# A change to a kernel

A Trainium2 kernel in Tile. Each change is traced through the code before it is run; then its result is given, and at the end why.

## The inputs

From the reference program:

~~~python
D_MODEL = 1024
BATCH = 1
SEQ = 128
DEPTH = 2
DEC_BATCH = 1
DEC_SEQ = 256
PAST_LEN = 128
GRID_W = 64
N_AB = (DEPTH + 1) // 2
N_CD = DEPTH // 2
EPS = 1e-6
NEG_INF = -1e30
S5_WIDTH = D_MODEL // 2
S5_GROUP = 16
S5_GROUPS = S5_WIDTH // S5_GROUP
S5_STATE = 64
S5_DIR_PARAMS = ('s5_lam_re', 's5_lam_im', 's5_log_dt', 's5_b_re', 's5_b_im', 's5_c_re', 's5_c_im')
GDN_DK = 128
GDN_DV = 128
GDN_HEADS = D_MODEL // 256
GDN_WIDTH = GDN_HEADS * GDN_DV
GDN_CHUNK = 64
SHORT_CONV = 3
HEAD_DIM = 64
C_HEADS = 8
C_KV_HEADS = 2
C_GROUP = C_HEADS // C_KV_HEADS
WINDOW = 128
Q_BLOCK = 128
D_HEADS = 4
D_VDIM = 2 * HEAD_DIM
ATTN_SCALE = HEAD_DIM ** -0.5
ROPE_THETA = 10000.0
D_FF = 2816
FFN_CONV = 3
MIX_WIDTH = S5_WIDTH + GDN_WIDTH
AB_SPLITS = [S5_WIDTH, S5_WIDTH + 3 * GDN_WIDTH, S5_WIDTH + 4 * GDN_WIDTH, S5_WIDTH + 4 * GDN_WIDTH + 2 * GDN_HEADS]
AB_IN = S5_WIDTH + 4 * GDN_WIDTH + 4 * GDN_HEADS
C_Q = C_HEADS * HEAD_DIM
C_KV = C_KV_HEADS * HEAD_DIM
~~~

The reference program's inputs, by name, type and shape:

~~~text
x_prompt: float32 [1, 128, 1024]
x_sample: float32 [1, 256, 1024]
c: float32 [1, 1024]
state_s5_re: float32 [1, 1, 2, 32, 64]
state_s5_im: float32 [1, 1, 2, 32, 64]
state_gdn: float32 [1, 1, 2, 4, 128, 128]
cache_c_k: float32 [1, 1, 128, 2, 64]
cache_c_v: float32 [1, 1, 128, 2, 64]
cache_d_k: float32 [1, 1, 128, 4, 2, 64]
cache_d_v: float32 [1, 1, 128, 4, 128]
c_ctx: float32 [1024]
w_mod: float32 [2, 1024, 6144]
b_mod: float32 [2, 6144]
norm1_g: float32 [2, 1024]
norm2_g: float32 [2, 1024]
w_in_ab: float32 [1, 1024, 2576]
w_out_ab: float32 [1, 1024, 1024]
s5_lam_re: float32 [1, 2, 32, 64]
s5_lam_im: float32 [1, 2, 32, 64]
s5_log_dt: float32 [1, 2, 32]
s5_b_re: float32 [1, 2, 32, 64, 16]
s5_b_im: float32 [1, 2, 32, 64, 16]
s5_c_re: float32 [1, 2, 32, 16, 64]
s5_c_im: float32 [1, 2, 32, 16, 64]
s5_d: float32 [1, 512]
s5_w_glu: float32 [1, 512, 512]
s5_b_glu: float32 [1, 512]
gdn_conv_w: float32 [1, 3, 1536]
gdn_a_log: float32 [1, 2, 4]
gdn_dt_bias: float32 [1, 2, 4]
gdn_norm_g: float32 [1, 128]
w_in_cd: float32 [1, 1024, 2304]
w_out_cd: float32 [1, 1024, 1024]
c_qn: float32 [1, 64]
c_kn: float32 [1, 64]
c_sink: float32 [1, 8]
d_qn: float32 [1, 64]
d_kn: float32 [1, 64]
d_lq1: float32 [1, 64]
d_lk1: float32 [1, 64]
d_lq2: float32 [1, 64]
d_lk2: float32 [1, 64]
d_subln: float32 [1, 128]
ffn_up: float32 [2, 1024, 5632]
ffn_conv_w: float32 [2, 3, 2816]
ffn_conv_b: float32 [2, 2816]
ffn_down: float32 [2, 2816, 1024]
~~~

## The kernel

This version passes the check below. Parts that the changes do not touch are left out, as marked.

~~~python
import heapq
import math
from contextlib import ExitStack, contextmanager
from itertools import chain
import numpy as np
import concourse.bass as bass
import concourse.tile as tile
from concourse import mybir
from concourse._compat import with_exitstack
F32 = mybir.dt.float32
F32R = mybir.dt.float32r
I32 = mybir.dt.int32
AF = mybir.ActivationFunctionType
ALU = mybir.AluOpType
AX = mybir.AxisListType
PSUM = bass.MemoryType.PSUM
DRAM = bass.MemoryType.DRAM
P = 128
D = 1024
KD = D // P
NCTX = 128
NLAT = 256
T = NCTX + NLAT
EPS = 1e-6
FF = 2816
KF = FF // P
SEGS = ((0, 0, NCTX), (1, NCTX, T))
QC = 4
NCH = T // QC
NCC = NCTX // QC
NLC = NLAT // QC
NG = 32
NCOL = NCH + 3
AB_BANKS = ("mod", "g1", "g1", "g3", "g3", "g2")
CD_BANKS = ("sc", "sc", "mm", "mm", "mm", "pt", "pt", "po")
MAGIC = 12582912.0
TWO_PI_DOWN = float(np.nextafter(np.float32(2 * math.pi), np.float32(0)))
INV_2PI = float(np.float32(1.0 / (2 * math.pi)))
LAM_INIT = 0.8 - 0.6 * math.exp(-0.3 * 1)
def _offsets(table):
    out, at = {}, 0
    for name, width in table:
        out[name] = (at, width)
        at += width
    return out, at
CST_FIRST = [
    ("nidx", QC + 1), ("one", 1), ("pih", 1), ("comb", 8), ("tstep", NCOL), ("zmask", NCOL), ("ident", 128),
    ("b16", 128),
]
CST_COLS = CST_FIRST + [
    ("ui", 128), ("li", 128), ("us", 128), ("ls", 128), ("nd", 128), ("b32", 128), ("b64", 128),
    ("o16", 128), ("o32", 128), ("o64", 128), ("par", 8), ("npar", 8), ("ind", 16), ("dinit", 32),
    ("wm0", 128), ("wm1", 128), ("rcos", 2 * 32), ("rsin", 2 * 32),
]
CST, NCST = _offsets(CST_COLS)
NCST_FIRST = sum(w for _, w in CST_FIRST)
SML_FIRST = [("cT", 16), ("lamre", 32), ("lamim", 32), ("logdt", 32), ("bmod0", 48), ("n1g", 16)]
SML_COLS = SML_FIRST + [
# ... lines 59 to 63 left out
SML, NSML = _offsets(SML_COLS)
NSML_FIRST = sum(w for _, w in SML_FIRST)
def _consts():
    c = {}
    i = np.arange(P)
    c["ident"] = np.eye(P)
    c["ui"] = i[:, None] <= i[None, :]
    c["li"] = i[:, None] >= i[None, :]
# ... lines 72 to 75 left out
        same = (i[:, None] // b) == (i[None, :] // b)
        c[f"b{b}"] = same
        c[f"o{b}"] = ((i[:, None] // (2 * b)) == (i[None, :] // (2 * b))) & ~same
    par = np.zeros((P, 8))
    for n, b in enumerate((16, 32, 64)):
        par[:, 2 * n] = (i // b) % 2 == 0
        par[:, 2 * n + 1] = (i // b) % 2 == 1
    c["par"] = par
    c["npar"] = -par
    c["nidx"] = np.broadcast_to(np.arange(QC + 1), (P, QC + 1))
    seq = lambda n: np.concatenate([[0], np.arange(n)])
    given = lambda n: np.concatenate([[0], np.ones(n)])
    for name, f in (("tstep", seq), ("zmask", given)):
        fwd, bwd = np.concatenate([f(NCC), f(NLC), [0]]), np.concatenate([f(NLC), f(NCC), [0]])[::-1]
        c[name] = np.concatenate([np.broadcast_to(fwd, (64, NCOL)), np.broadcast_to(bwd, (64, NCOL))])
    c["ind"] = (i[:, None] % 16) == np.arange(16)[None, :]
    dinit = np.zeros((P, 2, 16))
    for p in range(P):
        dinit[p, 0, p % 16] = 1
        dinit[p, 1, 15 - p % 16] = 1
    c["dinit"] = dinit.reshape(P, 32)
    c["wm0"] = np.where(i[None, :] <= i[:, None], 0.0, -1e30)
    c["wm1"] = np.where(i[:, None] <= i[None, :], 0.0, -1e30)
    comb = np.zeros((P, 8))
    for r in range(32):
        comb[32 * (r // 8) + r % 8, r % 8] = 1
    c["comb"] = comb
    c["one"] = np.ones((P, 1))
    c["pih"] = np.full((P, 1), math.pi / 2)
    quarter = 16
    inv = 10000.0 ** (-np.arange(quarter) / quarter)
    tok = np.arange(NLAT)
    rc, rs = np.zeros((P, 2, 2, 16)), np.zeros((P, 2, 2, 16))
    for tt in range(2):
        t = tok[tt * P:(tt + 1) * P]
        for half, pos in ((0, t // 64), (1, t % 64)):
            ang = pos[:, None].astype(np.float64) * inv[None, :]
            rc[:, tt, half], rs[:, tt, half] = np.cos(ang), np.sin(ang)
    c["rcos"], c["rsin"] = rc.reshape(P, 64), rs.reshape(P, 64)
    out = np.zeros((P, NCST), np.float32)
    for name, (at, w) in CST.items():
        out[:, at:at + w] = c[name]
    return out
def _tile_w(w, width):
    k, n = w.shape
    return np.ascontiguousarray(w.reshape(k // P, P, n // width, width).transpose(2, 1, 0, 3))
def prep(inp):
    a = {k: np.asarray(v) for k, v in inp.items()}
    o = {}
    x = np.concatenate([a["x_prompt"][0], a["x_sample"][0]], axis=0)
    o["xT"] = np.ascontiguousarray(x.T.reshape(KD, P, T).transpose(1, 0, 2))
    s = {}
# ... lines 128 to 151 left out
    for name, (at, w) in SML.items():
# ... lines 153 to 170 left out
    for at, width in ((0, 512), (512, 256), (1280, 512), (768, 512), (1792, 512)):
# ... lines 172 to 190 left out
class Trunk:
    def __init__(self, ctx, tc, I, O):
        self.ctx, self.tc, self.nc, self.I, self.O = ctx, tc, tc.nc, I, O
        self.tiles = {}
        nc = self.nc
        self.cp = ctx.enter_context(tc.tile_pool(name="cp", bufs=1))
        self.wp = ctx.enter_context(tc.tile_pool(name="wp", bufs=3))
# ... lines 198 to 200 left out
        self.cst = self.cp.tile([P, NCST], F32, name="cst")
        self.sml = self.cp.tile([P, NSML], F32, name="sml")
# ... lines 203 to 205 left out
    def c(self, name):
        at, w = CST[name]
        return self.cst[:, at:at + w]
    def s(self, name):
        at, w = SML[name]
        return self.sml[:, at:at + w]
    def uid(self, base):
        self.n += 1
        return f"{base}_{self.n}"
    def t(self, pool, shape, tag, dt=F32, bufs=None):
        bufs = bufs or pool.bufs
        name = self.uid(tag)
        self.tiles[name] = (pool.name, tag, bufs, self.n)
        return pool.tile(list(shape), dt, tag=tag, name=name, bufs=bufs)
    @contextmanager
    def banks(self, name, **tags):
        with self.tc.tile_pool(name=name, bufs=1, reuse_waits="tile", space=PSUM) as self.ps:
            self.pb = tags
            yield
    def bank(self, tag, shape=(P, T)):
        return self.t(self.ps, shape, tag, bufs=self.pb[tag])
    def mm(self, shape=(P, T)):
        return self.bank("mm", shape)
    def load_unit(self, src, cols=1024):
        nc = self.nc
        raw = self.t(self.wp, [P, 1024], "raw", bufs=3)
        nc.sync.dma_start(raw[:, :cols], src)
        wh = self.t(self.wp, [P, 1024], "wh", F32R, bufs=4)
        wl = self.t(self.wp, [P, 1024], "wl", F32R, bufs=4)
        nc.scalar.copy(wh[:, :cols], raw[:, :cols])
        nc.vector.tensor_sub(wl[:, :cols], raw[:, :cols], wh[:, :cols].bitcast(F32))
        return wh, wl
    def rsqrt(self, pool, y, v, tag):
        nc = self.nc
        shape = list(v.shape)
        h = self.t(pool, shape, tag + "h", I32)
        a = self.t(pool, shape, tag + "a")
        nc.vector.tensor_scalar(h, v.bitcast(I32), 1, None, ALU.logical_shift_right)
        nc.vector.tensor_scalar(y.bitcast(I32), h, -1, 0x5F3759DF, ALU.mult, ALU.add)
        for _ in range(3):
            nc.vector.tensor_mul(a, y, y)
            nc.vector.scalar_tensor_tensor(a, a, -0.5, v, ALU.mult, ALU.mult)
            nc.vector.scalar_tensor_tensor(y, a, 1.5, y, ALU.add, ALU.mult)
    def exp(self, pool, out, x, tag):
# ... lines 250 to 265 left out
        v.scalar_tensor_tensor(out, p, 1.0, ni.bitcast(F32), ALU.add, ALU.mult)
    def sub_round(self, pool, x, tag):
        v = self.nc.vector
        n = self.t(pool, list(x.shape), tag)
        v.tensor_scalar(n, x, MAGIC, MAGIC, ALU.add, ALU.subtract)
        v.tensor_sub(x, x, n)
    def s5_setup(self, keep, pool):
        nc, v, t = self.nc, self.nc.vector, self.t
        I = self.I
        S = self.S = {}
# ... lines 276 to 281 left out
        sh = [P, NG]
# ... lines 283 to 293 left out
        nidx = self.c("nidx")
# ... lines 295 to 299 left out
        ph = t(pool, [P, NG, QC], "s5ph")
        sn = t(pool, [P, NG, QC], "s5sn")
        cs = t(pool, [P, NG, QC], "s5cs")
# ... lines 303 to 328 left out
        tmp = t(pool, [P, NG, 16], "s5tb")
# ... lines 330 to 332 left out
        fib = fi.unsqueeze(2).to_broadcast([P, NG, 16])
        for out, sep, p0, p1, op in ((S["br"], Br, br, bi, ALU.subtract), (S["bi"], Bi, bi, br, ALU.add)):
            v.tensor_mul(out, frb, p0)
            v.tensor_mul(tmp, fib, p1)
            v.tensor_tensor(out, out, tmp, op)
            for d, sl in halves:
                nc.scalar.mul(sep[sl, :, d, :], out[sl], 1.0 if sep is Br else -1.0)
        for name in ("car", "cai", "bar", "bsn"):
            S[name] = t(keep, [P, NG, QC], "s5" + name)
        for d, sl in halves:
            o = (lambda ap: ap[sl]) if d == 0 else (lambda ap: ap[sl, :, ::-1])
            v.tensor_mul(o(S["car"]), mn[sl, :, 1:], cs[sl])
            v.tensor_mul(o(S["cai"]), mn[sl, :, 1:], sn[sl])
            v.tensor_mul(o(S["bar"]), mn[sl, :, QC - 1::-1], cs[sl])
            v.tensor_mul(o(S["bsn"]), mn[sl, :, QC - 1::-1], sn[sl])
        S["mq"] = mq = t(keep, sh, "s5mq")
        v.tensor_copy(mq, mn[:, :, QC])
        fq = t(pool, sh, "s5fq")
        v.tensor_scalar(fq, f1, float(QC), None, ALU.mult)
        self.sub_round(pool, fq, "s5rn")
        S["fh"], S["fl"] = fh, fl = t(keep, sh, "s5fh"), t(keep, sh, "s5fl")
        v.tensor_scalar(fh, fq, 24.0, 24.0, ALU.add, ALU.subtract)
        v.tensor_sub(fl, fq, fh)
        S["cN"], S["sN"] = t(keep, sh, "s5cN"), t(keep, sh, "s5sN")
        q = t(pool, sh, "s5qN")
        v.tensor_scalar(q, fh, float(NCC), None, ALU.mult)
        self.sub_round(pool, q, "s5rn")
        v.scalar_tensor_tensor(q, fl, float(NCC), q, ALU.mult, ALU.add)
        self.sub_round(pool, q, "s5rn")
        self.sincos(S["sN"], S["cN"], q)
        S["last_r"], S["last_i"] = t(keep, sh, "s5lr"), t(keep, sh, "s5li")
        S["kd"] = t(self.dp, [2, 16, 16, 2 * QC - 1, 16], "s5kd")
        S["tp"] = t(keep, [P, 16, 64], "s5tp")
    def sincos(self, sn, cs, ph):
        nc = self.nc
        nc.scalar.activation(sn, ph, AF.Sin, scale=TWO_PI_DOWN)
        nc.vector.scalar_tensor_tensor(ph, ph, -1.0, ph, ALU.mult, ALU.min)
        nc.scalar.activation(cs, ph, AF.Sin, scale=TWO_PI_DOWN, bias=self.c("pih"))
    def s5_prod(self, eng, o, out, x0, k0, x1, k1, op, tmp):
        gs = slice(8 * o, 8 * o + 8)
        sh4 = [P, 8, QC, 16]
        b = lambda ap: ap[:, gs].unsqueeze(2).to_broadcast(sh4)
        k = lambda ap: ap[:, gs].unsqueeze(3).to_broadcast(sh4)
        r = lambda ap: ap.rearrange("p g (j c) -> p g j c", j=QC)
        eng.tensor_tensor(r(out), b(x0), k(k0), ALU.mult)
        eng.tensor_tensor(r(tmp), b(x1), k(k1), ALU.mult)
        eng.tensor_tensor(out, out, tmp, op)
    def s5_tables(self, pool, tmp, o):
        nc, v, t, S = self.nc, self.nc.vector, self.t, self.S
        ident = self.c("ident")
        R = S["R"][o]
        gs = slice(8 * o, 8 * o + 8)
        sh = [P, 8, NCOL]
        step = self.c("tstep").unsqueeze(1).to_broadcast(sh)
        R["sn"] = t(pool, sh, "s5Rs", bufs=2)
        R["cs"] = t(pool, sh, "s5Rc", bufs=2)
        ph = R["cs"]
        v.tensor_mul(ph, S["fh"][:, gs].unsqueeze(2).to_broadcast(sh), step)
        self.sub_round(tmp, ph, "s5rr")
        q = t(tmp, sh, "s5rr")
        v.tensor_mul(q, S["fl"][:, gs].unsqueeze(2).to_broadcast(sh), step)
        v.tensor_add(ph, ph, q)
        self.sub_round(tmp, ph, "s5rr")
        self.sincos(R["sn"], R["cs"], ph)
        R["dec"] = t(pool, sh, "s5dec")
        v.tensor_mul(R["dec"], S["mq"][:, gs].unsqueeze(2).to_broadcast(sh),
                             self.c("zmask").unsqueeze(1).to_broadcast(sh))
        R["bt_r"] = t(pool, [P, 4, P], "s5btr", bufs=2)
        R["bt_i"] = t(pool, [P, 4, P], "s5bti", bufs=2)
        tv = t(tmp, [P, 8, 64], "s5rr")
        for key, x0, k0, x1, k1, op in (("bt_r", "br", "bar", "bi", "bsn", ALU.add),
                                        ("bt_i", "bi", "bar", "br", "bsn", ALU.subtract)):
            ba = t(tmp, [P, 8, 64], "s5tb")
            self.s5_prod(v, o, ba, S[x0], S[k0], S[x1], S[k1], op, tv)
            pt = self.bank("mod", [P, 4, P])
            for g in range(4):
                nc.tensor.transpose(pt[:, g, :], ba[:, 2 * g:2 * g + 2, :].rearrange("p g n -> p (g n)"), ident)
            nc.scalar.copy(R[key], pt)
        return R
    def s5_taps(self, keep, pool, o):
        nc, v, t, S = self.nc, self.nc.vector, self.t, self.S
        ident = self.c("ident")
        R = S.setdefault("R", {})[o] = {}
        gs = slice(8 * o, 8 * o + 8)
        R["ca_r"] = t(keep, [P, 8, 64], "s5car_", bufs=4)
        R["ca_i"] = t(keep, [P, 8, 64], "s5cai_", bufs=4)
        tg = t(pool, [P, 8, 64], "s5tg")
        self.s5_prod(v, o, R["ca_r"], S["cr"], S["car"], S["ci"], S["cai"], ALU.subtract, tg)
        tg = t(pool, [P, 8, 64], "s5tb")
        self.s5_prod(v, o, R["ca_i"], S["ci"], S["car"], S["cr"], S["cai"], ALU.add, tg)
        pk = self.mm([P, 4, 32])
        for g in range(8):
            gg = 8 * o + g
            h = 64 * (g % 2)
            for n, (ca, B) in enumerate((("ca_r", "Br"), ("ca_i", "Bi"))):
                nc.tensor.matmul(pk[h:h + 64, g // 2, :], R[ca][:, g, :], S[B][:, gg].rearrange("p d c -> p (d c)"),
                                 start=n == 0, stop=n == 1)
        kt = t(pool, [P, 2, 4, 16], "s5kt")
        nc.scalar.copy(kt, pk.rearrange("p g (d c) -> p d g c", d=2))
        p0 = self.mm([P, P])
        byp = []
        for name in ("br", "cr", "bi", "ci"):
            byp.append(t(pool, [P, P], "s5p" + name))
            nc.scalar.mul(byp[-1].rearrange("p (g q c) -> p q g c", g=2, q=4),
                          S[name][:, gs].rearrange("p (q g) c -> p q g c", g=2), -1.0 if name == "ci" else 1.0)
        nc.tensor.matmul(p0, byp[0], byp[1], start=True, stop=False)
        nc.tensor.matmul(p0, byp[2], byp[3], start=False, stop=True)
        k0 = t(pool, [P, P], "s5k0")
        v.tensor_mul(k0, p0, self.c("b16"))
        pt = self.mm([64, 2, P])
        for d in range(2):
            nc.tensor.transpose(pt[:, d, :], kt[:, d].rearrange("p g c -> p (g c)"), ident)
        ka = t(pool, [64, 2, 2 * QC - 1, 16], "s5ka")
        pr = pt.rearrange("p d (g j c) -> p d g j c", g=2, j=QC)
        nc.scalar.copy(ka[:, :, 0:QC - 1], pr[:, 1, :, 1:QC, :])
        nc.scalar.copy(ka[:, :, QC:], pr[:, 0, :, 0:QC - 1, :])
        for g in range(2):
            v.tensor_reduce(ka[:, g, QC - 1], k0[64 * g:64 * g + 64].rearrange("p (g c) -> p c g", g=8), AX.X, ALU.add)
            nc.sync.dma_start(S["kd"][g, 4 * o:4 * o + 4].rearrange("q c s e -> (q c) s e"), ka[:, g])
    def s5_toeplitz(self):
        S = self.S
        kd = S["kd"].rearrange("g q c s e -> g c q (s e)")
        for g in range(2):
            for j in range(QC):
                at = 64 * g + 16 * j
                self.nc.sync.dma_start(S["tp"][at:at + 16], kd[g][:, :, (QC - 1 - j) * 16:(QC - 1 - j) * 16 + 64])
    def s5_inputs(self, pool, uT):
        nc, t = self.nc, self.t
        ident = self.c("ident")
        um = t(pool, [NCH, 4, 2, QC, 16], "s5um")
        pu = self.bank("su", [NCH, QC, P])
        for j in range(QC):
            nc.tensor.transpose(pu[:, j, :], uT[:, j::QC], ident)
        for g in range(2):
            nc.scalar.copy(um[:, :, g].rearrange("k q j c -> k j q c"),
                           pu.rearrange("k j (q g c) -> k j g q c", q=4, g=2)[:, :, g])
        pU = self.bank("su", [P, 4, NCH])
        for q in range(4):
            nc.tensor.transpose(pU[:, q, :], um[:, q].rearrange("k g j c -> k (g j c)"), ident[0:NCH, 0:NCH])
        U = t(pool, [P, 4, NCOL], "s5U", bufs=4)
        nc.gpsimd.memset(U[:, :, 0:NCC + 2:NCC + 1], 0.0)
        nc.gpsimd.memset(U[:, :, NCOL - 1], 0.0)
        nc.scalar.copy(U[:, :, 1:NCC + 1], pU[:, :, 0:NCC])
        nc.scalar.copy(U[:, :, NCC + 2:NCOL - 1], pU[:, :, NCC:])
        return U
    def s5_octet(self, pool, o, uT, U, R):
        nc, v, t, S = self.nc, self.nc.vector, self.t, self.S
        ident = self.c("ident")
        gs = slice(8 * o, 8 * o + 8)
        f, b = slice(0, 64), slice(64, 128)
        sh = [P, 8, NCOL]
        xr, xi = (t(pool, sh, n, bufs=2) for n in ("s5A", "s5B"))
        hs = [P, 4, NCOL]
        for e in range(2):
            h = slice(64 * e, 64 * e + 64)
            sr, si = self.mm(hs), self.mm(hs)
            for out, key in ((sr, "bt_r"), (si, "bt_i")):
                for q in range(4):
                    nc.tensor.matmul(out[:, q, :], R[key][h, q, :], U[h, q, :], start=True, stop=True)
            cs, sn = R["cs"][:, e::2], R["sn"][:, e::2]
            for out, x0, x1, op in ((xr[:, e::2], sr, si, ALU.add), (xi[:, e::2], si, sr, ALU.subtract)):
                tmp = t(pool, hs, "s5C", bufs=1)
                v.tensor_mul(out, x0, cs)
                v.tensor_mul(tmp, x1, sn)
                v.tensor_tensor(out, out, tmp, op)
        for x_, st in ((xr, "st_re"), (xi, "st_im")):
            nc.scalar.copy(x_[f, :, NCC + 1], self.s(st)[f, gs])
            nc.scalar.copy(x_[b, :, NCOL - 1], self.s(st)[b, gs])
        G = []
        N = 8 * NCOL
        flat = lambda ap: ap.rearrange("p g k -> p (g k)")
        for x_, name, last in ((xr, "s5gr", "last_r"), (xi, "s5gi", "last_i")):
            g_ = t(pool, [P, N + 2], name)
            v.tensor_tensor_scan(g_[f, 2:N + 2], flat(R["dec"])[f], flat(x_)[f], 0.0, ALU.mult, ALU.add)
            v.tensor_tensor_scan(g_[b, N - 1::-1], flat(R["dec"])[b, ::-1], flat(x_)[b, ::-1], 0.0, ALU.mult, ALU.add)
            g_ = g_[:, 1:N + 1].rearrange("p (g k) -> p g k", g=8)
            nc.scalar.copy(S[last][f, gs], g_[f, :, NCC + 1])
            nc.scalar.copy(S[last][b, gs], g_[b, :, 0])
            G.append(g_[:, :, 1:NCOL - 1])
        cs, sn = R["cs"][:, :, 1:NCOL - 1], R["sn"][:, :, 1:NCOL - 1]
        terms = []
        for n, (x, k, mat) in enumerate(((G[0], cs, "ca_r"), (G[1], cs, "ca_i"), (G[1], sn, "ca_r"),
                                         (G[0], sn, "ca_i"))):
            y = t(pool, [P, 8, NCH + 1], ("s5A", "s5B")[n % 2], bufs=2)
            if n:
                v.scalar_tensor_tensor(y, x, -1.0, k, ALU.mult, ALU.mult)
            else:
                v.tensor_mul(y, x, k)
            terms.append((y, R[mat]))
        pY = self.bank("sy", [P, 4, NCH + 1])
        for q in range(4):
            for h in (f, b):
                nc.tensor.matmul(pY[h, q, :], S["tp"][h, 4 * o + q, :], U[h, q, 1:NCOL - 1], start=True, stop=False)
            for n, (y, mat) in enumerate(terms):
                for e, h in enumerate((f, b)):
                    nc.tensor.matmul(pY[h, q, :], mat[:, 2 * q + e, :], y[:, 2 * q + e, :], start=False, stop=n == 3)
        ys = t(pool, [P, 4, NCH], "gth", bufs=2)
        nc.scalar.copy(ys[:, :, 0:NCC], pY[:, :, 0:NCC])
        nc.scalar.copy(ys[:, :, NCC:], pY[:, :, NCC + 1:])
        pt = self.bank("su", [NCH, 4, P])
        for q in range(4):
            nc.tensor.transpose(pt[:, q, :], ys[:, q, :], ident)
        ym = t(pool, [NCH, QC, 4, 2, 16], "s5um")
        for g in range(2):
            nc.scalar.copy(ym[:, :, :, g].rearrange("k j q c -> k q j c"),
                           pt.rearrange("k q (g j c) -> k q g j c", g=2, j=QC)[:, :, g])
        pz = self.bank("su", [P, NCH, QC])
        for j in range(QC):
            nc.tensor.transpose(pz[:, :, j], ym[:, j].rearrange("k q g c -> k (q g c)"), ident[0:NCH, 0:NCH])
        v.scalar_tensor_tensor(uT, uT, self.s("s5d")[:, o:o + 1], pz.rearrange("p k j -> p (k j)"),
                               ALU.mult, ALU.add)
    def s5_states(self, pool):
        nc, t, S = self.nc, self.t, self.S
        eng = nc.vector
        for name, sign, x0, x1 in (("new_re", ALU.subtract, "cN", "sN"), ("new_im", ALU.add, "sN", "cN")):
            a, b = t(pool, [P, NG], "s5fa", bufs=2), t(pool, [P, NG], "s5fb", bufs=2)
            eng.tensor_mul(a, S["last_r"], S[x0])
            eng.tensor_mul(b, S["last_i"], S[x1])
            eng.tensor_tensor(a, a, b, sign)
            nc.sync.dma_start(self.O[name], a)
    def gdn_setup(self, pool):
        nc, t = self.nc, self.t
        self.gn05 = t(pool, [P, 1], "gn05")
        nc.vector.tensor_scalar(self.gn05, self.s("gng"), 0.5, None, ALU.mult)
    def gdn_gates(self, keep, pool, ab):
        nc, v, t = self.nc, self.nc.vector, self.t
        sh = [P, 3, 8]
# ... lines 560 to 584 left out
        self.beta = beta = t(keep, sh, "gbeta")
        nc.scalar.activation(beta, ab[:, :, 8:16], AF.Tanh, scale=0.5)
        v.tensor_scalar(beta, beta, 0.5, 0.5, ALU.mult, ALU.add)
        ps = self.bank("su", [P, 3, 3, 8])
# ... lines 589 to 593 left out
        self.E = E = t(keep, [P, 3, 3, 8], "gE")
# ... lines 595 to 597 left out
    def conv_silu2(self, pool, x, w):
        nc, v, t = self.nc, self.nc.vector, self.t
        y = t(pool, [P, T], "gcv", bufs=2)
        nc.scalar.activation(y, x, AF.Copy, scale=w[:, 1:2])
        for _, a, b in SEGS:
            v.scalar_tensor_tensor(y[:, a + 1:b], x[:, a:b - 1], w[:, 0:1], y[:, a + 1:b], ALU.mult, ALU.add)
            v.scalar_tensor_tensor(y[:, a:b - 1], x[:, a + 1:b], w[:, 2:3], y[:, a:b - 1], ALU.mult, ALU.add)
        nc.scalar.activation(x, y, AF.Tanh, scale=0.5)
        v.scalar_tensor_tensor(x, x, 1.0, y, ALU.add, ALU.mult)
    def gdn_inputs(self, keep, pool, tmp, pk, pq, pv, pz):
        nc, t = self.nc, self.t
        out = []
        for ps, tag in ((pk, "gkT"), (pq, "gqT"), (pv, "gvT")):
            out.append(t(keep, [P, T], tag, bufs=4))
            nc.scalar.copy(out[-1], ps)
        th = t(pool, [P, T], tmp, bufs=2)
        nc.scalar.activation(th, pz, AF.Tanh, scale=0.5)
        zs = t(self.cp, [P, T], "y", bufs=8)
        nc.vector.scalar_tensor_tensor(zs, th, 1.0, pz, ALU.add, ALU.mult)
        return (*out, zs)
    def gdn_convs(self, pool, h, kT, qT, vT, _):
        gw = self.s("gconv").rearrange("p (n k) -> p n k", k=3)
        for x, at in ((kT, 4), (qT, 0), (vT, 8)):
            self.conv_silu2(pool, x, gw[:, at + h])
    def gdn_core(self, pool, h, kT, qT, vT, zs):
        nc, v, t = self.nc, self.nc.vector, self.t
        ident = self.c("ident")
        g, beta, E, nE = self.g, self.beta, self.E, self.nE
# ... lines 626 to 628 left out
        for d, (strict, incl) in enumerate((("ls", "ui"), ("us", "li"))):
# ... lines 630 to 635 left out
            D = t(pool, s3, f"gD{d}")
# ... lines 637 to 644 left out
                nc.tensor.matmul(pss[:, n, c:c + 1], sq[:, P * c:P * c + P], self.c("one"), start=True, stop=True)
# ... lines 646 to 652 left out
        for c in range(3):
            nc.tensor.transpose(pt[:, c, :], kT[:, P * c:P * c + P], ident)
        kh = t(pool, s3, "gkh", bufs=3)
        v.tensor_mul(kh, pt, r[:, 0, :].unsqueeze(2).to_broadcast(s3))
        pt = self.bank("g1", s3)
        for c in range(3):
            nc.tensor.transpose(pt[:, c, :], vT[:, P * c:P * c + P], ident)
        vt = t(pool, s3, "gvt", bufs=2)
        nc.scalar.mul(vt, pt, 0.5)
        pt = self.bank("g1", s3)
        for c in range(3):
            nc.tensor.transpose(pt[:, c, :], kh[:, c, :], ident)
        khT = t(pool, s3, "gkhT", bufs=3)
        nc.scalar.copy(khT, pt)
        pg = self.bank("g1", s3)
        for c in range(3):
            nc.tensor.matmul(pg[:, c, :], khT[:, c, :], khT[:, c, :], start=True, stop=True)
        gram = t(pool, s3, "gsq")
        v.tensor_mul(gram, pg, bc3(self.c("nd")))
        pa = self.bank("g1", s3)
        for c in range(3):
            nc.tensor.matmul(pa[:, c, :], khT[:, c, :], qT[:, P * c:P * c + P], start=True, stop=True)
        A = t(pool, [P, 2, 3, P], "gA", bufs=2)
        M = t(pool, [P, 2, 3, P], "gM")
        N = t(pool, [P, 2, 3, P], "gN", bufs=2)
        for d in range(2):
# ... lines 679 to 683 left out
            for c in range(3):
                nc.tensor.transpose(pt[:, c, :], M[:, d, c, :], ident)
            nc.scalar.copy(N[:, d], pt)
        Tt = self.gdn_inverse(pool, M, N)
# ... lines 688 to 693 left out
        def unit(d, c, S):
            col = 4 * d + h
            X = vt[:, c, :]
            if S is not None:
                p1 = self.bank("g4", [P, P])
                nc.tensor.matmul(p1, khT[:, c, :], S, start=True, stop=True)
                X = t(pool, [P, P], "gX", bufs=2)
                v.scalar_tensor_tensor(X, p1, nE[:, c, col:col + 1], vt[:, c, :], ALU.mult, ALU.add)
            p2 = self.bank("g4", [P, P])
            nc.tensor.matmul(p2, Tt[:, d, c, :], X, start=True, stop=True)
            nc.scalar.activation(vn[:, d, c, :], p2, AF.Copy, scale=beta[:, c, col:col + 1])
        def state(d, c):
            col = 4 * d + h
            kd = t(pool, [P, P], "gkd", bufs=2)
            v.tensor_scalar(kd, kh[:, c, :], E[:, 1, c, col:col + 1], None, ALU.mult)
            p1 = self.bank("g4", [P, P])
            nc.tensor.matmul(p1, kd, vn[:, d, c, :], start=True, stop=True)
            if c == 0:
                nc.scalar.copy(gnew[:, d, :], p1)
            else:
                v.scalar_tensor_tensor(S1[d], S0[d], E[:, 2, c, col:col + 1], p1, ALU.mult, ALU.add)
        for d in range(2):
            first = 1 + d
            unit(d, first, S0[d])
# ... lines 718 to 725 left out
        for c in (1, 2, 0):
# ... lines 727 to 733 left out
            for d in range(2):
                S = S0[d] if c == 1 + d else S1[d]
                nc.tensor.matmul(pq_[:, d, :], qT[:, P * c:P * c + P], S, start=True, stop=True)
            x = t(pool, [P, P], "gox", bufs=2)
            nc.scalar.activation(x, pq_[:, 0, :], AF.Copy, scale=E[:, 0, c, h:h + 1])
            v.scalar_tensor_tensor(x, pq_[:, 1, :], E[:, 0, c, 4 + h:5 + h], x, ALU.mult, ALU.add)
            v.tensor_add(o[:, c, :], po, x)
# ... lines 741 to 751 left out
        for c in range(3):
            nc.tensor.transpose(pt[:, c, :], o[:, c, :], ident)
        v.scalar_tensor_tensor(zs, pt.rearrange("p c n -> p (c n)"), self.gn05, zs, ALU.mult, ALU.mult)
        return zs
    def gdn_inverse(self, pool, M, N):
        nc, v, t = self.nc, self.nc.vector, self.t
        ident = self.c("ident")
        s6 = [P, 6, P]
        f6 = lambda ap: ap.rearrange("p d c n -> p (d c) n")
# ... lines 761 to 796 left out
        W = t(pool, [P, 2, 3, 16], "gW")
        v.tensor_copy(W, self.c("dinit").rearrange("p (d r) -> p d r", d=2).unsqueeze(2).to_broadcast([P, 2, 3, 16]))
        tmp = t(pool, [P, 2, 3, 16], "gWt")
# ... lines 800 to 838 left out
        full = t(pool, s6, "gTc128", bufs=2)
# ... lines 840 to 857 left out
    def mod_setup(self):
        nc, t, cp = self.nc, self.t, self.cp
        cT = self.s("cT").rearrange("p (k v) -> p k v", k=KD)
        self.sc = sc = t(cp, [P, KD, 62], "msc")
        nc.gpsimd.memset(sc, 0.0)
        nc.scalar.activation(sc[:, :, 30:32], cT, AF.Silu)
        self.mod = [t(cp, [P, 48, 2], f"mod{l}") for l in range(2)]
# ... lines 865 to 883 left out
    def mod_columns(self, l, q, pr, bank):
        nc, t = self.nc, self.t
        rows = t(self.cp, [P, 512], "mrow")
        nc.scalar.copy(rows, pr)
        pc = self.bank(bank, [P, 4, 8])
        for n in range(4):
            nc.tensor.matmul(pc[:, n, :], rows[:, P * n:P * n + P], self.c("comb"), start=True, stop=True)
        sl = slice(16 * q, 16 * q + 16)
        nc.vector.tensor_add(self.mod[l][:, sl, :].rearrange("p (b n) c -> p n b c", b=4),
                             pc.rearrange("p n (b c) -> p n b c", b=4),
                             self.s(f"bmod{l}")[:, sl].rearrange("p (b n) -> p n b", b=4).unsqueeze(3)
                             .to_broadcast([P, 4, 4, 2]))
    def m(self, l, part, k, v):
        return self.mod[l][:, 8 * part + k, v:v + 1]
# ... lines 898 to 911 left out
                nc.tensor.matmul(pss[:, c:c + 1], part[:, P * c:P * c + P], self.c("one"),
                                 start=part is sum_ and c == 0, stop=part is sq and c == 2)
# ... lines 914 to 919 left out
            nc.tensor.matmul(pr[:, P * c:P * c + P], r[:, c:c + 1].to_broadcast([P, P]), self.c("ident"),
                             start=True, stop=True)
# ... lines 922 to 928 left out
        gs = t(pool, [P, KD, 2], "ngs")
# ... lines 930 to 944 left out
    def raw_mod(self, pool, l, which):
# ... lines 946 to 948 left out
        gs = t(pool, [P, KD, 2], "ngs")
# ... lines 950 to 963 left out
        return hh, hl
    def split(self, y, scale=None):
        nc = self.nc
        a, b = self.t(self.ap, [P, T], "ah", F32R), self.t(self.ap, [P, T], "al", F32R)
        if scale is None:
            nc.scalar.copy(a, y)
            nc.vector.tensor_sub(b, y, a.bitcast(F32))
        else:
            nc.scalar.mul(a, y, scale)
            nc.vector.scalar_tensor_tensor(b, y, scale, a.bitcast(F32), ALU.mult, ALU.subtract)
        return a, b
    def mm3(self, out, w, x, first, last):
        nc = self.nc
        (wh, wl), (xh, xl) = w, x
        nc.tensor.matmul(out, wl, xh, start=first, stop=False)
        nc.tensor.matmul(out, wh, xl, start=False, stop=False)
        nc.tensor.matmul(out, wh, xh, start=False, stop=last)
    def preload(self, srcs):
        return [self.load_unit(src) for src in srcs]
    def project(self, srcs, xh, xl, together=None, tag="mm", n=T):
        if together:
            out = [self.bank(tag, [P, n]) for tag in together]
# ... lines 986 to 992 left out
        for src in srcs:
# ... lines 994 to 1001 left out
    def residual(self, l, gate, n, ps):
        for c, s, e in SEGS:
            self.nc.vector.scalar_tensor_tensor(self.x[n][:, s:e], ps[:, s:e], self.m(l, gate, n, c),
                                                self.x[n][:, s:e], ALU.mult, ALU.add)
    def ffn(self, l):
        nc, v, t, tc = self.nc, self.nc.vector, self.t, self.tc
        with tc.tile_pool(name=f"fp{l}", bufs=2, reuse_waits="tile") as pool:
# ... lines 1009 to 1056 left out
    def layer_ab(self):
        nc, v, t, tc, I = self.nc, self.nc.vector, self.t, self.tc, self.I
        uT, heads = [], []
        with ExitStack() as outer:
            sk = outer.enter_context(tc.tile_pool(name="sk", bufs=1, side="right"))
            with self.banks("ps0", mm=2, pj=2, su=1, sy=1, mod=1, mq=1), \
                    tc.tile_pool(name="sp", bufs=1, reuse_waits="tile") as sp:
                with tc.tile_pool(name="st", bufs=1, reuse_waits="tile") as st:
# ... lines 1065 to 1071 left out
                    R = {o: self.s5_tables(sp, st, o) for o in range(2)}
                    pre = self.preload([I["w_in_ab"][n] for n in range(4)])
                    hh, hl = self.norm_mod(st, 0, 0, pr)
                kq = outer.enter_context(tc.tile_pool(name="kq", bufs=1, side="right", reuse_waits="tile"))
                with tc.tile_pool(name="sw", bufs=1, reuse_waits="tile") as sw:
# ... lines 1077 to 1080 left out
                    U = [self.s5_inputs(sw, u) for u in uT]
# ... lines 1082 to 1095 left out
            self.load_x(self.ctx.enter_context(tc.tile_pool(name="xp", bufs=1, reuse_waits="tile")))
            with self.banks("ps1", g1=2, g2=1, g3=2, g4=2, mod=1), \
                    tc.tile_pool(name="gp", bufs=1, reuse_waits="tile") as gp:
# ... lines 1099 to 1109 left out
    def gelu2(self, pool, u, tag, bufs):
        nc, v = self.nc, self.nc.vector
        sq = self.t(pool, [P, T], tag, bufs=bufs)
        nc.scalar.activation(sq, u, AF.Square)
        v.tensor_scalar(sq, sq, 0.044715, 1.0, ALU.mult, ALU.add)
        v.tensor_mul(sq, sq, u)
        nc.scalar.activation(sq, sq, AF.Tanh, scale=math.sqrt(2 / math.pi))
        v.scalar_tensor_tensor(u, sq, 1.0, u, ALU.add, ALU.mult)
    def s5_gate(self, pool, uT):
# ... lines 1119 to 1122 left out
        for half in range(2):
            wh, wl = self.load_unit(self.I["w_glu"][half])
            for j in range(2):
# ... lines 1126 to 1132 left out
                v.scalar_tensor_tensor(uT[n], th, 1.0, uT[n], ALU.add, ALU.mult)
    def gdn_head(self, keep, pool, o, hh, hl, tag, tmp):
        ps = self.project([self.I["w_in_ab"][4 + 4 * o + n] for n in range(4)], hh, hl, tag=tag)
        x = self.gdn_inputs(keep, pool, tmp, *ps)
        self.gdn_convs(pool, o, *x)
        return x
# ... lines 1139 to 1149 left out
            nc.tensor.transpose(pab[:, c, :], abT[:, P * c:P * c + P], self.c("ident")[0:16, 0:16])
# ... lines 1151 to 1153 left out
    def load_x(self, pool):
        xt = self.t(pool, [P, KD, T], "xt")
        self.nc.scalar.dma_start(xt, self.I["xT"])
        self.x = [xt[:, k, :] for k in range(KD)]
    def out_half(self, l, src, half, y, tags):
        for unit in range(4):
            wh, wl = self.load_unit(src[4 * half + unit])
            for i in range(2):
                ps = self.bank(tags[(2 * unit + i) % len(tags)])
                for k in range(4):
                    sl = slice(512 * i + P * k, 512 * i + P * k + P)
                    self.mm3(ps, (wh[:, sl], wl[:, sl]), y[k], k == 0, k == 3)
                self.residual(l, 2, 2 * unit + i, ps)
    def layer_cd(self):
        nc, v, t, tc, I = self.nc, self.nc.vector, self.t, self.tc, self.I
        ident = self.c("ident")
        with tc.tile_pool(name="dpl", bufs=1, reuse_waits="tile") as pool:
# ... lines 1171 to 1224 left out
            def to_features(x, n, tag, cols=3):
                out = []
                for j in range(n):
                    pt = self.bank("pt", [P, cols, P])
                    for c in range(cols):
                        nc.tensor.transpose(pt[:, c, :], x(c)[:, P * j:P * j + P], ident)
                    o = t(pool, [P, cols * P], f"{tag}{j}")
                    nc.scalar.copy(o, pt.rearrange("p c n -> p (c n)"))
                    out.append(o)
                return out
# ... lines 1235 to 1263 left out
    def lambdas(self, pool):
        nc, v, t = self.nc, self.nc.vector, self.t
        s = t(pool, [P, 2], "lms")
        pr = t(pool, [P, 64], "lmp")
        for n in range(2):
            v.tensor_mul(pr, self.s(f"lq{n + 1}"), self.s(f"lk{n + 1}"))
            v.tensor_reduce(s[:, n:n + 1], pr, AX.X, ALU.add)
        e = t(pool, [P, 2], "lme")
        self.exp(pool, e, s, "lm")
        lam = t(pool, [P, 1], "lml")
        v.tensor_scalar(lam, e[:, 1:2], e[:, 0:1], -LAM_INIT, ALU.subtract, ALU.add)
        return lam
    def attn_c(self, pool, qT, kT, vc, cv_):
        nc, v, t = self.nc, self.nc.vector, self.t
        ident = self.c("ident")
# ... lines 1279 to 1336 left out
        ident = self.c("ident")
# ... lines 1338 to 1391 left out
    def run(self):
        nc, t = self.nc, self.t
        self.ap = self.ctx.enter_context(self.tc.tile_pool(name="ap", bufs=8))
        self.dp = self.ctx.enter_context(self.tc.tile_pool(name="dp", bufs=1, space=DRAM))
        self.mod_setup()
        self.layer_ab()
        self.np = self.ctx.enter_context(self.tc.tile_pool(name="np", bufs=1, reuse_waits="tile"))
# ... lines 1399 to 1406 left out
ENGINE = {"EngineType.PE": "pe", "EngineType.Activation": "act", "EngineType.DVE": "dve", "EngineType.Pool": "pool",
          "EngineType.SP": "sp"}
LATENCY = {("act", "dve"): 150, ("act", "pe"): 275, ("act", "pool"): 165, ("act", "act"): 70, ("dve", "act"): 160,
           ("dve", "dve"): 127, ("dve", "pe"): 270, ("dve", "pool"): 205, ("pe", "act"): 210, ("pe", "dve"): 200,
           ("pe", "pool"): 225, ("pool", "act"): 150, ("pool", "dve"): 100, ("pool", "pe"): 205}
STARTED, BEHIND, WAITED = -1, 0, 1
DMA_RATE, DMA_FIXED = 350.0, 2000.0
PE_GHZ, PE_TICK, PE_WARM = 2.4, 4096 / 1.2, 1210.0
class Order:
    def __init__(self, tc, tiles):
        self.tc = tc
        self.tiles = tiles
        self.pools = {p.name: p for p in tc.info.pools}
        self.insts, self.engine, self.dma, self.bytes, self.pred = [], [], [], [], []
# ... lines 1421 to 1430 left out
    def follow(self, b, a, kind):
        if a != b:
            self.pred[b][a] = max(self.pred[b].get(a, STARTED), kind)
    def is_psum(self, name):
        return name in self.tiles and self.pools[self.tiles[name][0]].space == PSUM
    @staticmethod
    def region(t, off, ap):
        if t.name.startswith("out_"):
            return 0, 1, off, off + 1 + sum((c - 1) * abs(s) for s, c in ap)
        free = math.prod(t.shape[1:])
        lo = hi = off % free
        for s, c in ap[1:]:
            lo, hi = lo + min(0, (c - 1) * s), hi + max(0, (c - 1) * s)
        return off // free, off // free + ap[0][1], lo, hi + 1
    def trace(self):
        live, last_write, reads, last = {}, {}, {}, {}
# ... lines 1447 to 1532 left out
        at = 0
# ... lines 1534 to 1553 left out
    def passes(inst):
        return 1 if "float32r" in str(inst.ins[0].dtype) else 2 if inst.is_transpose else 4
# ... lines 1556 to 1573 left out
    def latency(self, a, b, kind):
        if "pools" in (self.engine[a], self.engine[b]):
            return 0.0
        if self.dma[a]:
            return DMA_FIXED + self.bytes[a] / DMA_RATE
        return 0.0 if kind == BEHIND else LATENCY.get((self.engine[a], self.engine[b]), 100)
# ... lines 1580 to 1597 left out
    def columns(self, k):
        inst = self.insts[k]
        (rows, cols), (_, c0) = tuple(inst.tile_size or (P, P)), tuple(inst.tile_position or (0, 0))
        held = range(c0 // 32, (c0 + cols) // 32)
        out = math.prod(tuple(x)[1] for x in list(inst.outs[0].bass_ap.ap)[1:])
        return held, out / PE_GHZ * self.passes(inst) * rows * cols / (P * P)
# ... lines 1604 to 1669 left out
    def apply(self):
        start = self.schedule()
        after = mybir.DependencyInfo(mybir.DependencyClass.NoSync, mybir.DependencyReason.DATA)
        for e in ENGINE.values():
            line = sorted((k for k in range(len(self.insts)) if self.engine[k] == e), key=lambda k: (start[k], k))
            for a, b in zip(line, line[1:]):
                self.tc.add_manual_dep(self.insts[b], self.insts[a].name, after, reason="issue order")
_INS = ["xT", "sml", "cst", "w_mod", "w_in_ab", "w_ab", "w_out_ab", "w_glu", "w_in_cd", "w_out_cd", "ffn_up",
        "ffn_down", "s5_b_re", "s5_b_im", "s5_c_re", "s5_c_im", "st_gdn", "cck", "ccv", "cdk", "cdv"]
_OUTS = {"yT": (P, KD, T), "new_re": (P, NG), "new_im": (P, NG), "new_gdn": (P, 8 * P), "new_ck": (P, P),
         "new_cv": (P, P), "new_dk": (P, 512), "new_dv": (P, 512)}
@with_exitstack
def kernel_body(ctx, tc, ins, outs):
    trunk = Trunk(ctx, tc, ins, outs)
    trunk.run()
    return trunk.tiles
def kernel(**inputs):
# ... lines 1687 to 1691 left out
    for name in _INS:
        a = np.ascontiguousarray(arrs[name])
        feed[f"in_{name}_dram"] = a
        ins[name] = nc.dram_tensor(f"in_{name}_dram", a.shape, mybir.dt.from_np(a.dtype), kind="ExternalInput").ap()
    for name, shape in _OUTS.items():
        outs[name] = nc.dram_tensor(f"out_{name}_dram", shape, F32, kind="ExternalOutput").ap()
    with tile.TileContext(nc, schedule_with_timeline_sim=True) as tc:
        tiles = kernel_body(tc, ins, outs)
# ... lines 1700 to 1708 left out
    return tuple(np.ascontiguousarray(o) for o in outs)
~~~

## The check

Each version is built for the chip and then run in the instruction-level simulator with its race detector on. The run must end, and the outputs must be finite and agree with the reference within bounds. A version can fail by a data race, a semaphore race, a deadlock, NaN or inf, wrong values, a read of memory that it has not written, or a refusal by the build. The simulator fills memory that was never written with NaN and refuses most reads of bytes that still belong to an earlier tile. Tile gives a tile its slot at its first write; tiles of one tag take their slots in the order in which the code first writes them, while other ready work may be reordered; a deadlock over slots is found when the kernel is built. The race detector takes semaphore waits and drains, with what follows from them, as order. Queue order serves between TensorE's matmuls and transposes, except in the row-tile case below; on another engine it does not order a compute instruction's write after an earlier compute instruction's read, whatever the distance. It also counts as data races, when nothing orders them, two engines on one PSUM bank and 32-partition quadrant, reads included; two matmuls from different row tiles of one tiling mode into one bank and quadrant; and two Pool instructions in which different Q7 cores both read or both write the same 16 partitions, the cores being counted from each operand's start partition. A wait on an engine's compute instruction covers its earlier compute instructions. Most reads of SBUF or PSUM bytes last written under another tensor's name are refused, padding included.

## Change 1, to the kernel above

~~~diff
--- before.py
+++ after.py
@@ -44,7 +44,7 @@
         at += width
     return out, at
 CST_FIRST = [
-    ("nidx", QC + 1), ("one", 1), ("pih", 1), ("comb", 8), ("tstep", NCOL), ("zmask", NCOL), ("ident", 128),
+    ("nidx", QC + 1), ("one", 1), ("pih", 1), ("magic", 1), ("comb", 8), ("tstep", NCOL), ("zmask", NCOL), ("ident", 128),
     ("b16", 128),
 ]
 CST_COLS = CST_FIRST + [
@@ -86,7 +86,7 @@
     seq = lambda n: np.concatenate([[0], np.arange(n)])
     given = lambda n: np.concatenate([[0], np.ones(n)])
     for name, f in (("tstep", seq), ("zmask", given)):
-        fwd, bwd = np.concatenate([f(NCC), f(NLC), [0]]), np.concatenate([f(NLC), f(NCC), [0]])[::-1]
+        fwd, bwd = np.concatenate([f(NCC), f(NLC), [0]]), np.concatenate([f(NLC), f(NCC), [0]])
         c[name] = np.concatenate([np.broadcast_to(fwd, (64, NCOL)), np.broadcast_to(bwd, (64, NCOL))])
     c["ind"] = (i[:, None] % 16) == np.arange(16)[None, :]
     dinit = np.zeros((P, 2, 16))
@@ -101,6 +101,7 @@
         comb[32 * (r // 8) + r % 8, r % 8] = 1
     c["comb"] = comb
     c["one"] = np.ones((P, 1))
+    c["magic"] = np.full((P, 1), MAGIC)
     c["pih"] = np.full((P, 1), math.pi / 2)
     quarter = 16
     inv = 10000.0 ** (-np.arange(quarter) / quarter)
@@ -383,20 +384,26 @@
         R = S["R"][o]
         gs = slice(8 * o, 8 * o + 8)
         sh = [P, 8, NCOL]
-        step = self.c("tstep").unsqueeze(1).to_broadcast(sh)
         R["sn"] = t(pool, sh, "s5Rs", bufs=2)
         R["cs"] = t(pool, sh, "s5Rc", bufs=2)
-        ph = R["cs"]
-        v.tensor_mul(ph, S["fh"][:, gs].unsqueeze(2).to_broadcast(sh), step)
-        self.sub_round(tmp, ph, "s5rr")
-        q = t(tmp, sh, "s5rr")
-        v.tensor_mul(q, S["fl"][:, gs].unsqueeze(2).to_broadcast(sh), step)
-        v.tensor_add(ph, ph, q)
-        self.sub_round(tmp, ph, "s5rr")
-        self.sincos(R["sn"], R["cs"], ph)
+        ph, n = R["cs"], t(tmp, sh, "s5rr")
         R["dec"] = t(pool, sh, "s5dec")
-        v.tensor_mul(R["dec"], S["mq"][:, gs].unsqueeze(2).to_broadcast(sh),
-                             self.c("zmask").unsqueeze(1).to_broadcast(sh))
+        for g in range(8):
+            nc.scalar.mul(ph[:, g], self.c("tstep"), S["fh"][:, 8 * o + g:8 * o + g + 1])
+        nc.scalar.activation(n, ph, AF.Identity, bias=self.c("magic"))
+        v.scalar_tensor_tensor(ph, n, MAGIC, ph, ALU.subtract, ALU.subtract)
+        n = t(tmp, sh, "s5rr")
+        for g in range(8):
+            nc.scalar.mul(n[:, g], self.c("tstep"), S["fl"][:, 8 * o + g:8 * o + g + 1])
+        v.tensor_sub(ph, ph, n)
+        n = t(tmp, sh, "s5rr")
+        nc.scalar.activation(n, ph, AF.Identity, bias=self.c("magic"))
+        v.scalar_tensor_tensor(ph, n, MAGIC, ph, ALU.subtract, ALU.subtract)
+        nc.scalar.activation(R["sn"], ph, AF.Sin, scale=TWO_PI_DOWN)
+        nc.scalar.activation(ph, ph, AF.Abs)
+        nc.scalar.activation(ph, ph, AF.Sin, scale=-TWO_PI_DOWN, bias=self.c("pih"))
+        for g in range(8):
+            nc.scalar.mul(R["dec"][:, g], self.c("zmask"), S["mq"][:, 8 * o + g:8 * o + g + 1])
         R["bt_r"] = t(pool, [P, 4, P], "s5btr", bufs=2)
         R["bt_i"] = t(pool, [P, 4, P], "s5bti", bufs=2)
         tv = t(tmp, [P, 8, 64], "s5rr")
@@ -488,7 +495,8 @@
             sr, si = self.mm(hs), self.mm(hs)
             for out, key in ((sr, "bt_r"), (si, "bt_i")):
                 for q in range(4):
-                    nc.tensor.matmul(out[:, q, :], R[key][h, q, :], U[h, q, :], start=True, stop=True)
+                    nc.tensor.matmul(out[f, q, :], R[key][h, q, f], U[h, q, :], start=True, stop=True)
+                    nc.tensor.matmul(out[b, q, :], R[key][h, q, b], U[h, q, ::-1], start=True, stop=True)
             cs, sn = R["cs"][:, e::2], R["sn"][:, e::2]
             for out, x0, x1, op in ((xr[:, e::2], sr, si, ALU.add), (xi[:, e::2], si, sr, ALU.subtract)):
                 tmp = t(pool, hs, "s5C", bufs=1)
@@ -497,17 +505,16 @@
                 v.tensor_tensor(out, out, tmp, op)
         for x_, st in ((xr, "st_re"), (xi, "st_im")):
             nc.scalar.copy(x_[f, :, NCC + 1], self.s(st)[f, gs])
-            nc.scalar.copy(x_[b, :, NCOL - 1], self.s(st)[b, gs])
+            nc.scalar.copy(x_[b, :, 0], self.s(st)[b, gs])
         G = []
         N = 8 * NCOL
         flat = lambda ap: ap.rearrange("p g k -> p (g k)")
         for x_, name, last in ((xr, "s5gr", "last_r"), (xi, "s5gi", "last_i")):
             g_ = t(pool, [P, N + 2], name)
-            v.tensor_tensor_scan(g_[f, 2:N + 2], flat(R["dec"])[f], flat(x_)[f], 0.0, ALU.mult, ALU.add)
-            v.tensor_tensor_scan(g_[b, N - 1::-1], flat(R["dec"])[b, ::-1], flat(x_)[b, ::-1], 0.0, ALU.mult, ALU.add)
+            v.tensor_tensor_scan(g_[:, 2:N + 2], flat(R["dec"]), flat(x_), 0.0, ALU.mult, ALU.add)
             g_ = g_[:, 1:N + 1].rearrange("p (g k) -> p g k", g=8)
             nc.scalar.copy(S[last][f, gs], g_[f, :, NCC + 1])
-            nc.scalar.copy(S[last][b, gs], g_[b, :, 0])
+            nc.scalar.copy(S[last][b, gs], g_[b, :, NCOL - 1])
             G.append(g_[:, :, 1:NCOL - 1])
         cs, sn = R["cs"][:, :, 1:NCOL - 1], R["sn"][:, :, 1:NCOL - 1]
         terms = []
@@ -519,16 +526,20 @@
             else:
                 v.tensor_mul(y, x, k)
             terms.append((y, R[mat]))
-        pY = self.bank("sy", [P, 4, NCH + 1])
+        pY, pB = self.bank("sy", [P, 4, NCH + 1]), self.mm([P, 4, NCH + 1])
         for q in range(4):
             for h in (f, b):
                 nc.tensor.matmul(pY[h, q, :], S["tp"][h, 4 * o + q, :], U[h, q, 1:NCOL - 1], start=True, stop=False)
             for n, (y, mat) in enumerate(terms):
                 for e, h in enumerate((f, b)):
-                    nc.tensor.matmul(pY[h, q, :], mat[:, 2 * q + e, :], y[:, 2 * q + e, :], start=False, stop=n == 3)
+                    for d, r in enumerate((f, b)):
+                        nc.tensor.matmul((pY if d == e else pB)[h, q, :], mat[r, 2 * q + e, :],
+                                         y[r, 2 * q + e, ::-1] if d else y[r, 2 * q + e, :],
+                                         start=n == 0 and d != e, stop=n == 3)
         ys = t(pool, [P, 4, NCH], "gth", bufs=2)
-        nc.scalar.copy(ys[:, :, 0:NCC], pY[:, :, 0:NCC])
-        nc.scalar.copy(ys[:, :, NCC:], pY[:, :, NCC + 1:])
+        for to, src in ((slice(0, NCC), slice(0, NCC)), (slice(NCC, NCH), slice(NCC + 1, NCH + 1))):
+            nc.scalar.copy(ys[:, :, to], pY[:, :, src])
+            v.tensor_add(ys[:, :, to], ys[:, :, to], pB[:, :, src])
         pt = self.bank("su", [NCH, 4, P])
         for q in range(4):
             nc.tensor.transpose(pt[:, q, :], ys[:, q, :], ident)
@@ -705,7 +716,7 @@
         def state(d, c):
             col = 4 * d + h
             kd = t(pool, [P, P], "gkd", bufs=2)
-            v.tensor_scalar(kd, kh[:, c, :], E[:, 1, c, col:col + 1], None, ALU.mult)
+            nc.scalar.mul(kd, kh[:, c, :], E[:, 1, c, col:col + 1])
             p1 = self.bank("g4", [P, P])
             nc.tensor.matmul(p1, kd, vn[:, d, c, :], start=True, stop=True)
             if c == 0:
~~~

### Trace

1. The hunks, in order.
- H1: `cst` gains the column `magic` inside `CST_FIRST`; later offsets move by 1.
- H2: the backward halves of `tstep` and `zmask` lose `[::-1]`.
- H3: the host fills `c["magic"]`.
- H4: `s5_tables` moves phase, rounding and `dec` work to ScalarE; it touches `s5Rs`, `s5Rc`, `s5dec`, and three tiles of tag `s5rr`.
- H5: each `sr`/`si` matmul splits into output halves `f` and `b`; `b` reads `U[h, q, ::-1]`; PSUM tag `mm`.
- H6: backward seed moves to column 0, one scan covers 128 partitions, backward last state is read at `NCOL - 1`.
- H7: new PSUM tile `pB` (tag `mm`); term matmuls split into K=64 halves over `pY` and `pB`; `ys` becomes a copy plus an add.
- H8: `kd` in `state` moves from VectorE to ScalarE.

2. Sizes. NCH = 96, NCC = 32, NLC = 64, NCOL = 99 = 33 + 65 + 1. `pB` is 4 × 97 × 4 = 1552 bytes and `sr` is 1584 bytes, each inside one 2 KiB bank. Pool `ps0` still totals 2+2+1+1+1+1 = 8 banks. `cst` grows by 4 bytes a partition.

3. H1 to H3. Is `magic` written before use? `NCST_FIRST` is a sum over `CST_FIRST` and `_consts` fills `out` by name, so width and content follow. The DMA of `cst` is left out. The only printed readers of `tstep` and `zmask` are in `s5_tables`.

4. H4, signs. Let a = fh·step. The activation gives n = a + MAGIC in fp32, so n − MAGIC = round(a). The first `scalar_tensor_tensor` gives ph = round(a) − a = −frac(a). `v.tensor_sub(ph, ph, n)` gives −(frac(a) + fl·step) = −p. The second rounding gives round(−p) + p = frac(p), the old sign. `sn` = sin(2π·ph) as before. Then sin(π/2 − 2π|ph|) equals the old min(−ph, ph) form with positive scale. The values agree.

5. H4, slots and operands. Can tag `s5rr` deadlock? The `bufs` of `st` is 1. The first `n` is last read by the first `scalar_tensor_tensor`, the second by `tensor_sub`, the third by the second `scalar_tensor_tensor`; each read precedes the next tile's first write in the code, and none needs a later tile. `tv` follows the third. Each `n` and `ph` is fully written, g = 0..7, before its read. The scales are `[P,1]` fp32 SBUF operands, which the Trainium skill, "ScalarE: Activation LUTs", allows for scale and bias. The eight multiplies write disjoint slices `[:, g]`. H8 uses the same form on SBUF operands, and `kd` is written whole before its matmul.

6. H5 and H6, layout. `U` has column 0 zero, 1..32 context, 33 zero, 34..97 latent, 98 zero. Reversed: column 0 zero, 1..64 latent reversed, 65 zero, 66..97 context reversed, 98 zero. That matches `f(NLC), f(NCC), [0]`: `zmask` is 0 at 0, 65 and 98, and the seed goes to column 0. The scan writes `g_` 2..N+1; the view from 1 gives column k the state after input k−1. Backward column 98 is the state after input 97, context chunk 0, the old column 0. `G` takes columns 1..97, raw index 2 and up, all written. Reversed y index i is view column 97−i, which is the state after reversed input 96−i, original column i+2. The old backward scan gave view column i+1 the state through original column i+2. They agree.

7. H5, row tiles. For e = 0 both operands start at partition 0; outputs `f` and `b` are column tiles 0 and 64 in different quadrants. For e = 1 the rows start at 64 and `sr`, `si` are new tiles. With `mm=2` they reuse the banks of e = 0 only after the VectorE readers release them, a semaphore wait that follows the earlier matmuls. Every matmul has `start=True, stop=True`, so cleared bits harm nothing. The Trainium skill does not say whether a moving operand may step backwards; a refusal is possible and is not shown by the printed lines.

8. H7, slot of `pB`. It takes an `mm` slot after `sr` or `si` of e = 1 is read, and those reads feed `xr` and `xi` and need nothing of this `pB`. No cycle is printed; the callers in `layer_ab` are left out.

9. H7, the loop for q = 0. The `tp` matmuls: h = f runs rows 0..63 into `pY[f]` (quadrants 0, 1), h = b runs rows 64..127 into `pY[b]` (quadrants 2, 3), both with start. For n = 0:
- e=0, d=0: rows 0..63 into `pY[f]`, start false.
- e=0, d=1: rows 64..127 into `pB[f]`, start true.
- e=1, d=0: rows 0..63 into `pB[b]`, start true.
- e=1, d=1: rows 64..127 into `pY[b]`, start false.
n = 1, 2, 3 repeat the routing without start, and q = 1..3 repeat it at column q × 97. Do two row tiles meet in one bank and quadrant? `pY[f]` sees only row tile 0 and `pY[b]` only row tile 64, the `tp` matmuls included; `pB[f]` only row tile 64 and `pB[b]` only row tile 0. `pY if d == e else pB` keeps them apart within an octet. Across octets `pY` keeps the same mapping, and `pB`'s bank passes through a release by VectorE.

10. H7, written bits. The Trainium skill, "PSUM — Partial Sum Buffer", states that a start clears the bits of the whole bank only in the quadrants written. `pB[f]` and `pB[b]` start in separate quadrants, each on the first matmul of its group (`n == 0 and d != e`). Group q finishes before group q+1 starts, since matmuls complete in program order, so the clearing meets no open group; finished data stays. The sum `pY + pB` for half e is `tp` plus rows f plus rows b, the old K=128 contraction split in two.

11. H7, evacuation. ScalarE reads bank `pY`, VectorE reads bank `pB`: different banks. `tensor_add` has one PSUM input and one SBUF input, which is legal. First trip: `ys[:, :, 0:32]` from columns 0..31; second: `ys[:, :, 32:96]` from 33..96. The add follows the copy by a read-after-write on `ys`, and the second copy writes a slice disjoint from what the first add touches. All 97 columns × 4 × 128 partitions of `pB` are written.

12. Removed instructions. The second scan goes; it carried waits on `dec` and `x_`, which the single scan also reads. `dec` has `bufs` 1 and is now written by ScalarE; `s5_tables` runs for o = 0, 1 before any octet, so the `dec` writes of o = 1 wait for octet 0's scans. Does ScalarE's queue block on them? Octet 0 needs ScalarE copies, which must be ordered ahead of those eight multiplies. Ready work may be reordered, and the multiplies feed only octet 1's scan, so the dataflow has no cycle. The final order comes from `schedule`, which is left out.

13. Weighing. No fault follows from the printed lines: values match in steps 4 and 6, flags in step 10. Open possibilities are a refusal of the reversed moving operand and an issue order that stalls on `s5dec`, neither established. The riskiest new access is the split term matmul into shared PSUM banks, closed by `(pY if d == e else pB)[h, q, :]` with `start=n == 0 and d != e`. The forecast is a pass.

Verdict before the run: it passes the check (chance of passing: 66 in 100).

### Result

The version passed the check.

## Why change 1 passed

A near version failed with a data race:

~~~text
PsumBankConflict: PSUM bank conflict (core 0): PE WRITE(sy_253_1063) and the earlier PE WRITE(sy_253_1063) both use PSUM bank 0, partitions 64-95, and nothing orders them: the earlier instruction is PE instruction #361 and engine PE is only synchronized with PE instructions through #342. PSUM collision: two Tensor Engine matmuls from different row tiles (stationary operands at SBUF partitions 0 and 64, tiling mode 64x64) write the same PSUM bank quadrant (partitions 64-127 and 64-127) without ordering. The PE array runs different row tiles of one tiling mode concurrently; on trn2 this is NRT error 1004 (PSUM_COLLISION) at 4 or more fp32 columns per matmul and silently wrong sums at 1-2 colum [cut]
~~~

From that version to this one:

~~~diff
--- before.py
+++ after.py
@@ -533,8 +533,8 @@
             for n, (y, mat) in enumerate(terms):
                 for e, h in enumerate((f, b)):
-                    nc.tensor.matmul(pY[h, q, :], mat[f, 2 * q + e, :], y[f, 2 * q + e, :], start=False, stop=n == 3)
-                for e, h in enumerate((f, b)):
-                    nc.tensor.matmul(pB[h, q, :], mat[b, 2 * q + e, :], y[b, 2 * q + e, ::-1], start=n == 0,
-                                     stop=n == 3)
+                    for d, r in enumerate((f, b)):
+                        nc.tensor.matmul((pY if d == e else pB)[h, q, :], mat[r, 2 * q + e, :],
+                                         y[r, 2 * q + e, ::-1] if d else y[r, 2 * q + e, :],
+                                         start=n == 0 and d != e, stop=n == 3)
         ys = t(pool, [P, 4, NCH], "gth", bufs=2)
         for to, src in ((slice(0, NCC), slice(0, NCC)), (slice(NCC, NCH), slice(NCC + 1, NCH + 1))):
@@ -717,5 +717,5 @@
             col = 4 * d + h
             kd = t(pool, [P, P], "gkd", bufs=2)
-            v.tensor_scalar(kd, kh[:, c, :], E[:, 1, c, col:col + 1], None, ALU.mult)
+            nc.scalar.mul(kd, kh[:, c, :], E[:, 1, c, col:col + 1])
             p1 = self.bank("g4", [P, P])
             nc.tensor.matmul(p1, kd, vn[:, d, c, :], start=True, stop=True)
~~~

The easiest place to break was the split of the K=128 term matmuls into K=64 halves. Before the change they were full-height, and the two `tp` matmuls, rows 0..63 into `pY[f]` and rows 64..127 into `pY[b]`, wrote different quadrants. After the split each matmul belongs to a row tile.

The rule comes from the Trainium skill, "PSUM — Partial Sum Buffer": two TensorE writes from different row tiles of one tiling mode must not meet in one bank and quadrant, because queue order does not separate them. The message states the same rule.

The near version sent `mat[f, 2 * q + e, :]` into `pY[h, q, :]` for both `h`. So `pY[b]`, partitions 64-127, took row tile 0 from the terms and row tile 64 from `S["tp"][h, 4 * o + q, :]`. The message names tile `sy_253_1063`, stationary partitions 0 and 64, mode 64x64; instruction #361 is likely a `tp` matmul with `h = b`.

`(pY if d == e else pB)` routes so that `pY[f]` and `pB[b]` see only row tile 0, and `pY[b]` and `pB[f]` only row tile 64. `start=n == 0 and d != e` opens each `pB` group once. A run on a chip: not run.

The trace in hindsight. The forecast was right. Step 9 decided it by listing the row tile that reaches each half of `pY` and `pB`, the `tp` matmuls included; step 10 closed the flags. The result settles two open doubts for the build and the simulator: the reversed operand `U[h, q, ::-1]` of step 7 was accepted, and the `s5dec` order of step 12 did not stall. It settles nothing about a backward-stepping moving operand on the chip. Step 3 (the `cst` load), step 8 (the callers in `layer_ab`) and step 12 (`schedule`, the order of the octet calls) rested partly on left-out lines.

To carry over. When a K=128 matmul is split into K=64 halves, list for each PSUM bank and 32-partition quadrant the start partition of every stationary operand that writes it, including matmuls already there. Each quadrant must see one row tile of that tiling mode unless a semaphore wait or an explicit drain lies between them.
